# A change to a kernel

A Trainium2 kernel in raw Bass. Each change is traced through the code before it is run; then its result is given, and at the end why.

## The inputs

From the reference program:

~~~python
D_MODEL = 1024
BATCH = 1
SEQ = 512
DEPTH = 1
MEM_LEN = 256
DN_ALPHA = (2 * DEPTH) ** 0.25
DN_BETA = (8 * DEPTH) ** -0.25
LN_EPS = 1e-5
NEG = -1e30
FORCE = 1e9
RET_HEADS = 4
RET_DIM = D_MODEL // 2 // RET_HEADS
RET_CHUNK = 128
RET_ROPE_BASE = 10000.0
NSA_HEADS = 8
NSA_KV_GROUPS = 2
NSA_HPG = NSA_HEADS // NSA_KV_GROUPS
NSA_DIM = D_MODEL // 2 // NSA_HEADS
CMP_LEN = 32
CMP_STRIDE = 16
CMP_HIDDEN = 256
SEL_LEN = 64
SEL_TOPK = 16
WIN = 512
Q_BLOCK = 128
ROPE_THETA = 500000.0
ROPE_DIMS = NSA_DIM // 4
RET_WIDTH = RET_HEADS * RET_DIM
NSA_WIDTH = NSA_HEADS * NSA_DIM
MIX_WIDTH = RET_WIDTH + NSA_WIDTH
KV_WIDTH = NSA_KV_GROUPS * NSA_DIM
IN_SIZES = [RET_WIDTH] * 4 + [NSA_WIDTH] + [KV_WIDTH] * 6 + [3 * NSA_HEADS]
IN_COLS = sum(IN_SIZES)
XATT_HEADS = 4
XATT_DIM = D_MODEL // XATT_HEADS
N_EXPERTS = 64
TOP_K = 8
N_GROUPS = 8
TOPK_GROUPS = 4
EXPERT_FF = 256
SHARED_FF = 256
ROUTED_SCALE = 2.5
MOE_BLOCK = 128
~~~

The reference program's inputs, by name, type and shape:

~~~text
x: float32 [1, 512, 1024]
mem: float32 [1, 256, 1024]
positions: int32 [1, 512]
w_in: float32 [1, 1024, 3352]
cmp_pe_k: float32 [1, 32, 64]
cmp_pe_v: float32 [1, 32, 64]
cmp_w1_k: float32 [1, 2048, 256]
cmp_w2_k: float32 [1, 256, 64]
cmp_w1_v: float32 [1, 2048, 256]
cmp_w2_v: float32 [1, 256, 64]
w_out: float32 [1, 1024, 1024]
ln1_g: float32 [1, 1024]
ln1_b: float32 [1, 1024]
w_xq: float32 [1, 1024, 1024]
w_xkv: float32 [1, 1024, 2048]
w_xo: float32 [1, 1024, 1024]
ln2_g: float32 [1, 1024]
ln2_b: float32 [1, 1024]
w_router: float32 [1, 1024, 64]
router_bias: float32 [1, 64]
w_gate: float32 [1, 64, 1024, 256]
w_up: float32 [1, 64, 1024, 256]
w_down: float32 [1, 64, 256, 1024]
ws_gate: float32 [1, 1024, 256]
ws_up: float32 [1, 1024, 256]
ws_down: float32 [1, 256, 1024]
ln3_g: float32 [1, 1024]
ln3_b: float32 [1, 1024]
~~~

## The kernel

This version passes the check below. Parts that the changes do not touch are left out, as marked.

~~~python
from contextlib import ExitStack
import numpy as np
import concourse.bass as bass
from concourse import mybir
F32 = mybir.dt.float32
BF16 = mybir.dt.bfloat16
I32 = mybir.dt.int32
U32 = mybir.dt.uint32
ALU = mybir.AluOpType
ACT = mybir.ActivationFunctionType
AX = mybir.AxisListType
DS = bass.DynSlice
P = 128
T = 512
D = 1024
TT = T // P
KD = D // P
MEM = 256
ALPHA = 2.0 ** 0.25
EPS = 1e-5
NEG = -1e30
RH, RD = 4, 128
NH, NG, ND = 8, 2, 64
HPG = NH // NG
NCMP, CMP_LEN, CMP_STRIDE, CMP_HID = 31, 32, 16, 256
RROT, NROT = RD // 2, 8
NFREQ = RROT + NROT
XH = 4
NE, TOPK, GROUPS, TOPG, FF = 64, 8, 8, 4, 256
EPG = NE // GROUPS
SCALE_W = 2.5
BLK = 128
# ... lines 33 to 36 left out
OOB = 8192.0
C_ID, C_CAUS, C_INV, C_EPS = 0, 128, 256, 256 + NFREQ
NC_A = C_EPS + 4
NC_B = TT * NCMP * 2
R_TRI, R_ONE, R_IOTA, R_TRI64, R_TOK = 0, 128, 256, 384, 448
NC_R = R_TOK + 2 * TT
# ... lines 43 to 67 left out
class Units:
    def __init__(self, names):
        self.at = {name: n for n, name in enumerate(names)}
        self.n = len(names)
    def no(self, *name):
        return self.at[name if len(name) > 1 else name[0]]
W_COLS = [512] * 6 + [280]
PROJ = Units([("in", c, t) for c in range(7) for t in range(TT)]
# ... lines 76 to 81 left out
TRAN = Units([("x", t, j) for t in range(TT) for j in range(2)]
# ... lines 83 to 94 left out
             + [("sh", t) for t in range(TT)])
SCORE = Units([("ret", h, k) for h in range(RH) for k in range(TT)]
              + [("hid", j) for j in range(2)] + [("kvc", 0)]
# ... lines 98 to 104 stand in the diff
          + [("out", 0), ("out", 1), ("xq", 0), ("xq", 1), ("xo", 0), ("xo", 1), ("sgu", 0), ("sdn", 0)])
SLOT = [n % 4 for n in range(len(CHUNKS))]
SLOT[-1] = 2
# ... lines 108 to 113 left out
def build(nc, io, out):
    ctx = ExitStack()
    base = (nc.sbuf_base + 31) // 32 * 32
    KB = 1024
    def at(name, shape, dt, offset):
        return nc.alloc_sbuf_tensor_at(name, shape, dt, offset=base + offset)
    def sem(name):
        return ctx.enter_context(nc.semaphore(name))
    O_RING, O_DOWN, O_X, O_A, O_B, O_C, O_D, O_E, O_F = (k * KB for k in (0, 64, 96, 112, 128, 144, 160, 176, 200))
    ring = [at(f"ring{s}", [P, 4096], F32, O_RING + s * 16 * KB) for s in range(4)]
    xres = at("xres", [P, TT, D], F32, O_X)
# ... lines 125 to 159 left out
    probx = [at(f"probx{b}", [P, MEM], F32, O_E + (8 + b) * KB) for b in range(2)]
    lng = at("lng", [P, 2, D], F32, O_D + 8 * KB)
    x2T = at("x2T", [P, KD, T], F32, O_B)
# ... lines 163 to 171 stand in the diff
    hot8 = at("hot8", [P, TOPK, NE], F32, O_D + 3 * KB)
    hot8w = at("hot8w", [P, TOPK, NE], F32, O_D + 5 * KB)
    maskt = at("maskt", [P, TT, NE], F32, O_A)
    gtop = at("gtop", [P, TT, GROUPS, 8], F32, O_A + 1 * KB)
    rsmall = at("rsmall", [P, 1024], F32, O_A + 2 * KB)
    wdown = [at(f"wdown{b}", [P, 2, D], F32, O_DOWN + b * 8 * KB) for b in range(2)]
    xg = [at(f"xg{b}", [P, D], F32, O_DOWN + (16 + 4 * b) * KB) for b in range(2)]
    ysb = [at(f"ysb{b}", [P, D], F32, O_DOWN + (24 + 4 * b) * KB) for b in range(2)]
# ... lines 180 to 182 left out
    eactT = at("eactT", [P, 2, BLK], F32, O_E + 6 * KB)
    onehot = at("onehot", [P, TT, BLK], BF16, O_E + 7 * KB)
    posm = at("posm", [P, TT, NE], F32, O_E + 8 * KB)
    krank = at("krank", [P, TT, NE], F32, O_E + 9 * KB)
    info = at("info", [P, TT, 4], BF16, O_E + 10 * KB)
    wtop = at("wtop", [P, TT, TOPK], F32, O_E + 10 * KB + 64)
# ... lines 189 to 194 left out
    scur = [at(f"scur{b}", [P, 1], I32, O_E + 12 * KB + 192 + 32 * b) for b in range(2)]
    first_down = at("first_down", [P, 8], F32, O_E + 12 * KB + 384)
    smid = [at(f"smid{b}", [P, 1], I32, O_E + 12 * KB + 320 + 32 * b) for b in range(2)]
    gfl = at("gfl", [P, 1], F32, O_E + 12 * KB + 256)
    mcon = at("mcon", [P, BLK], F32, O_E + 12 * KB + 512)
    lng3 = at("lng3", [P, 2, D], F32, O_E + 14 * KB)
# ... lines 201 to 209 left out
    stat = at("stat", [P, 4, 6], F32, O_F + 6080)
    mv = at("mv", [P, TT, 2], F32, O_F + 6208)
    std = at("std", [P, TT], F32, O_F + 6240)
# ... lines 213 to 221 left out
    eps = c1[:, C_EPS:C_EPS + 1]
    def pair(name):
        return [ctx.enter_context(nc.psum_tensor(f"{name}{b}", [P, 512], F32)) for b in range(2)]
    pp, tp, sp_, op = pair("proj"), pair("tran"), pair("score"), pair("outp")
    x2_dram = nc.dram_tensor("x2_rows", [T, D], F32, kind="Internal").ap()
    y_dram = nc.dram_tensor("y_rows", [T * TOPK, D], F32, kind="Internal").ap()
    x_in = [sem(f"x_in{t}") for t in range(TT)]
    const_in, decay_in, mem_loaded, cmp_in, ln_in = (sem(n) for n in ("const_in", "decay_in", "mem_loaded", "cmp_in", "ln_in"))
    pe_in, route_in = sem("pe_in"), sem("route_in")
    loaded = [sem(f"loaded{s}") for s in range(4)]
    proj_done, tran_done, score_done, outp_done = (sem(n) for n in ("proj_done", "tran_done", "score_done", "outp_done"))
    proj_free, tran_free, score_free, outp_free = ([sem(f"{n}_free{b}") for b in range(2)] for n in ("proj", "tran", "score", "outp"))
    dve_step, act_step = sem("dve_step"), sem("act_step")
    angles_ready, tables_ready = sem("angles_ready"), sem("tables_ready")
    staged, raw_staged = sem("staged"), sem("raw_staged")
    sig_read = sem("sig_read")
    gates_ready = sem("gates_ready")
    rets_ready, rstd_asked, rstd_ready, oret_ready = (sem(n) for n in ("rets_ready", "rstd_asked", "rstd_ready", "oret_ready"))
    zeros_ready, pv_done, smid_ready, loop_step = (sem(n) for n in ("zeros_ready", "pv_done", "smid_ready", "loop_step"))
    sp_turn = sem("sp_turn")
    pool_turn = sem("pool_turn")
    ab_ready, hid_ready, kvcmp_ready = sem("ab_ready"), sem("hid_ready"), sem("kvcmp_ready")
    pc_asked, pc_exp, pc_ready = sem("pc_asked"), sem("pc_exp"), sem("pc_ready")
    max_ready, exp_ready, prob_ready = sem("max_ready"), sem("exp_ready"), sem("prob_ready")
    var_ready, std_ready = sem("var_ready"), sem("std_ready")
# ... lines 247 to 253 stand in the diff
    hot_ready, idx_done, idx_ready = sem("hot_ready"), sem("idx_done"), sem("idx_ready")
    gathered = [sem(f"gathered{b}") for b in range(2)]
    scattered = [sem(f"scattered{b}") for b in range(2)]
    xgT_done, xgT_a, xgT_d = sem("xgT_done"), sem("xgT_a"), sem("xgT_d")
    h_done, egate_ready, eact_ready, eT_done, eT_ready = (sem(n) for n in ("h_done", "egate_ready", "eact_ready", "eT_done", "eT_ready"))
    y_done, y_act, y_dve = sem("y_done"), sem("y_act"), sem("y_dve")
    list_ready, moe_set = sem("list_ready"), sem("moe_set")
    y_in = [[sem(f"y_in{b}{i}") for i in range(2)] for b in range(2)]
    sum_done, fin_ready, out_saved = sem("sum_done"), sem("fin_ready"), sem("out_saved")
    def wait_done(eng, units, done, *name):
        eng.wait_ge(done, units.no(*name) + 1)
    def chunk_view(slot, blocks, cols):
        return ring[slot][:, 0:blocks * cols].rearrange("p (k n) -> p k n", k=blocks)
    def chunk_parts(name):
        kind, c = name
        n = CHUNK_NO[name]
        kp = lambda w: w.rearrange("(k p) n -> p k n", p=P)
        if kind == "in":
            v = chunk_view(SLOT[n], KD, W_COLS[c])
            return v, [(v, kp(io["w_in"][:, 512 * c:512 * c + W_COLS[c]]))]
        if kind == "w1":
            v = chunk_view(SLOT[n], 16, CMP_HID)
            return v, [(v, kp(io["cmp_w1_k" if c == 0 else "cmp_w1_v"]))]
        if kind == "sgu":
            v = ring[SLOT[n]][:, :].rearrange("p (g k n) -> p g k n", g=2, k=KD)
            return v, [(v[:, 0], kp(io["ws_gate"])), (v[:, 1], kp(io["ws_up"]))]
        if kind == "sdn":
            v = chunk_view(SLOT[n], 2, D)
            return v, [(v, kp(io["ws_down"]))]
        w = {"xkv": "w_xkv", "out": "w_out", "xq": "w_xq", "xo": "w_xo"}[kind]
        v = chunk_view(SLOT[n], KD, 512)
        return v, [(v, kp(io[w][:, 512 * c:512 * c + 512]))]
    def chunk_loaded(name):
        n = CHUNK_NO[name]
        return loaded[SLOT[n]], 16 * sum(len(chunk_parts(CHUNKS[m])[1]) for m in range(n + 1) if SLOT[m] == SLOT[n])
    def chunk_used(name):
        kind, c = name
        if kind == "w1":
            return score_done, SCORE.no("hid", c) + 1
        last = {"in": ("in", c, TT - 1), "xkv": ("xk", 4 * c + 3) if c < 2 else ("xv", 1, c - 2),
                "out": ("out", TT - 1, 1), "xq": ("xq", 4 * c + 3), "xo": ("xo", TT - 1, 1),
                "sgu": ("sgu", TT - 1), "sdn": ("sdn", TT - 1, 1)}[kind]
# ... lines 296 to 353 left out
    def _(pool):
        with nc.allow_non_contiguous_dma(reason="a few small rows"):
# ... lines 356 to 358 left out
            pool.dma_start(mem_in[:, :, :], io["mem"].rearrange("(m p) n -> p m n", p=P)).then_inc(mem_loaded, 16)
            for j, w in enumerate(("cmp_pe_k", "cmp_pe_v")):
                pool.dma_start(pe2[:, j, :], io[w].rearrange("(l h) d -> (h d) l", h=2)).then_inc(pe_in, 16)
            pool.dma_start(ccmp[:, :, :, :], io["c_cmp"].rearrange("p (a t c) -> p a t c", a=2, t=TT)).then_inc(pe_in, 16)
            pool.wait_ge(outp_done, OUTP.no("ret", RH - 1) + 1)
            for j in range(2):
                pool.dma_start(w2k[:, :, j, :], io["cmp_w2_k"].rearrange("(k p) d -> p k d", p=P)).then_inc(cmp_in, 16)
            pool.dma_start(w2v[:, :, :], io["cmp_w2_v"].rearrange("(k p) d -> p k d", p=P)).then_inc(cmp_in, 16)
            def load_norm(dst, n):
                for j, w in enumerate(("g", "b")):
                    src = io[f"ln{n}_{w}"].rearrange("(o n) -> o n", o=1).to_broadcast([P, D])
                    pool.dma_start(dst[:, j, :], src).then_inc(ln_in, 16)
            pool.wait_ge(score_done, SCORE.no("hid", 1) + 1)
# ... lines 372 to 385 stand in the diff
            pool.indirect_dma_start(out=xg[b][:, :], out_offset=None, in_=x2_dram[:, :],
                                    in_offset=bass.IndirectOffsetOnAxis(ap=gidx[b][:, 0:1], axis=0),
                                    bounds_check=T - 1, oob_is_err=False).then_inc(gathered[b], 16)
        def scatter(b):
            pool.indirect_dma_start(out=y_dram[:, :],
                                    out_offset=bass.IndirectOffsetOnAxis(ap=scur[b][:, 0:1], axis=0),
                                    in_=ysb[b][:, :], in_offset=None,
                                    bounds_check=T * TOPK - 1, oob_is_err=False).then_inc(scattered[b], 16)
# ... lines 394 to 418 left out
    def _(pe):
        mm, count = nc.tensor.matmul, {"p": 0, "t": 0, "s": 0, "o": 0}
        def take(key, units, free, name):
            n = units.no(*name)
            assert n == count[key], (name, n, count[key])
            count[key] += 1
            if n >= 2:
                pe.wait_ge(free[n % 2], n // 2)
            return n % 2
        def transposes(name, parts):
            b = take("t", TRAN, tran_free, name)
            for src, dst in parts:
                rows = src.shape[0]
                last = nc.tensor.transpose(dst(tp[b]), src, ident[0:rows, 0:rows])
            last.then_inc(tran_done, 1)
        def four(src, blocks):
            return [(src[:, k * P:(k + 1) * P], lambda bank, j=j: bank[:, j * P:(j + 1) * P])
                    for j, k in enumerate(blocks)]
# ... lines 437 to 441 left out
        def proj_chunk(c, after=None):
# ... lines 443 to 586 left out
        def att_pv(n):
# ... lines 588 to 605 left out
            if h % 2 == 1 and br == 1:
                last.then_inc(outp_done, 1)
            else:
                last.then_inc(pv_done, 1)
        for n in range(len(ATT) + LAG + 2):
            if n < len(ATT):
                att_scores(n)
            if LAG <= n < len(ATT) + LAG:
# ... lines 614 to 619 stand in the diff
        for b in range(2):
            pe.wait_ge(outp_free[b], (RH + NH // 2) // 2)
        for t in range(TT):
            for n in range(2):
                b = take("p", PROJ, proj_free, ("out", t, n))
# ... lines 625 to 639 stand in the diff
            for d in range(4):
                b = take("p", PROJ, proj_free, ("xq", 4 * c + d))
                for k in range(KD):
                    last = mm(pp[b][:, :], w[:, k, d * P:(d + 1) * P], x1T[:, k, :], start=(k == 0), stop=(k == KD - 1))
                last.then_inc(proj_done, 1)
        for d in range(KD - 2, KD):
            m = PROJ.no("xq", d)
            pe.wait_ge(proj_free[m % 2], m // 2 + 1)
# ... lines 648 to 671 left out
                x_pv((n - LAG - 1) // TT)
        w = [chunk_parts(("xo", n))[0] for n in range(2)]
        for n in range(2):
# ... lines 675 to 707 stand in the diff
                b = take("p", PROJ, proj_free, ("sdn", t, n))
                for k in range(2):
# ... lines 710 to 717 stand in the diff
                mm(sp_[b][:, t * NE:(t + 1) * NE], tri if u == t else one, maskt[:, u, :], start=(u == 0), stop=(u == t))
# ... lines 719 to 738 stand in the diff
            return last
        def rows_T(b):
# ... lines 741 to 749 left out
        for b in range(2):
            pe.wait_ge(hot_ready, b + 1)
# ... lines 752 to 763 stand in the diff
            for b in range(2):
                pe.wait_ge(e_gu_in[b], j * 32 + 32)
# ... lines 766 to 789 left out
    def _(act):
        steps = [0]
        def link(ins):
            steps[0] += 1
            ins.then_inc(act_step, 1)
            act.wait_ge(act_step, steps[0])
        def take(units, done, free, *name):
            wait_done(act, units, done, *name)
            return units.no(*name) % 2
        def copy_T(name, dst, src=None, scale=1.0):
            b = take(TRAN, tran_done, tran_free, *name)
            src = src(tp[b]) if src else tp[b][:, :].rearrange("p (k t) -> p k t", k=4)
# ... lines 802 to 912 left out
        for n in range(len(ATT) + LAG):
            if n < len(ATT):
# ... lines 915 to 919 left out
                nc.scalar.activation(prob[n % 2][:, 0:(q + 1) * P], sp_[b][:, 0:(q + 1) * P], ACT.Exp,
                                     bias=nmax[:, n % 2, 0:1], accum_out=rsum[:, n % 2, 0:1]).then_inc(exp_ready, 1)
# ... lines 922 to 930 left out
        def norm_std(which):
            for t in range(TT):
                act.wait_ge(var_ready, TT * which + t + 1)
                nc.scalar.activation(std[:, t:t + 1], mv[:, t, 1:2], ACT.Sqrt, bias=eps).then_inc(std_ready, 1)
                if which < 2 and t >= 1:
                    norm_T(which, t - 1)
            if which < 2:
                norm_T(which, TT - 1)
        def norm_T(which, t):
            kind, dst = (("x1", x1T), ("x2", x2T))[which]
            for j in range(2):
                copy_T((kind, t, j), dst[:, 4 * j:4 * j + 4, t * P:(t + 1) * P])
# ... lines 943 to 951 left out
        for n in range(len(XU) + LAG):
            if n < len(XU):
                b = SCORE.no("x", *XU[n]) % 2
                act.wait_ge(xmax_ready, n + 1)
                if n >= 2:
                    wait_done(act, TRAN, tran_done, "px", *XU[n - 2])
                nc.scalar.activation(probx[n % 2][:, :], sp_[b][:, 0:MEM], ACT.Exp, bias=nmax[:, n % 2, 0:1],
                                     accum_out=rsum[:, n % 2, 0:1]).then_inc(xexp_ready, 1)
            if n >= LAG:
                h, t = XU[n - LAG]
                if t == 0 and h >= 2:
                    wait_done(act, OUTP, outp_done, "x", h - 2, 1)
                copy_T(("px", h, t), PX[h % 2][:, :, t * P:(t + 1) * P], part(2))
# ... lines 965 to 981 stand in the diff
        def y_half(b, j):
            act.wait_ge(y_done, j * 2 + (2 - b))
            act.wait_ge(scattered[b], j * 16 + 16)
            nc.scalar.activation(ysb[b][:, 0:512], op[0][:, :], ACT.Copy).then_inc(y_act, 1)
        act.wait_ge(moe_set, 7)
        act.sem_inc(eT_ready, 1)
        act.sem_inc(y_act, 1)
# ... lines 989 to 1005 left out
    def _(dve):
        V = nc.vector
        steps = [0]
        def mark(ins):
            steps[0] += 1
            return ins.then_inc(dve_step, 1)
        def link(ins=None):
            if ins is not None:
                mark(ins)
            dve.wait_ge(dve_step, steps[0])
# ... lines 1016 to 1029 left out
        for s in range(2):
            flat = turns[:, s, :, :].rearrange("p t f -> p (t f)")
            src = ang[:, :, :].rearrange("p t f -> p (t f)")
            for a in (A1, A2, A3):
                link(V.scalar_tensor_tensor(out=flat, in0=n_turns[:, s, :], scalar=-a, in1=src, op0=ALU.mult, op1=ALU.add))
                src = flat
# ... lines 1036 to 1051 left out
        for c in range(2):
            for t in range(TT):
# ... lines 1054 to 1059 left out
                for s in range(2):
                    tb = tab[:, s, t, 0:RROT].rearrange("p (o f) -> p o f", o=1).to_broadcast([P, 2 * RH, RROT])
                    ins = V.tensor_tensor(rott[:, s, :].rearrange("p (h f) -> p h f", f=RROT), src, tb, ALU.mult)
# ... lines 1063 to 1145 left out
        for j in range(2):
            for half in range(2):
                lo = ND * half
                for g in range(NG):
                    src = kvcT[lo:lo + ND, 2 * j + g, :]
                    last_c = V
                    for part in range(2):
# ... lines 1153 to 1155 left out
                        ins = V.tensor_tensor(ab[lo:lo + ND, j, 8 * part:8 * part + 8, g, :], blk, pe_v, ALU.add)
# ... lines 1157 to 1160 left out
        for t in range(TT):
# ... lines 1162 to 1164 left out
            bc = lambda a, n: ccmp[:, a, t, :].rearrange("p (o c) -> p o c", o=1).to_broadcast([P, n, NCMP])
            wide = lambda x: x.rearrange("p (h o) -> p h o", o=1).to_broadcast([P, NH, NCMP])
# ... lines 1167 to 1188 left out
        for n in range(len(ATT)):
            q = ATT[n][3]
            b = SCORE.no("att", n) % 2
            wait_done(dve, SCORE, score_done, "att", n)
            diag = sp_[b][:, q * P:(q + 1) * P]
            link(V.tensor_tensor(diag, diag, causal, ALU.add))
            V.tensor_reduce(nmax[:, n % 2, 0:1], sp_[b][:, 0:(q + 1) * P], AX.X, ALU.max, negate=True).then_inc(max_ready, 1)
# ... lines 1196 to 1213 stand in the diff
            dve.wait_ge(std_ready, TT * which + t + 1)
            dve.wait_ge(var_ready, TT * which + t + 1)
            link(V.reciprocal(rinv[:, 0, t:t + 1], std[:, t:t + 1]))
            link(V.tensor_scalar(x, x, mv[:, t, 0:1], rinv[:, 0, t:t + 1], ALU.subtract, ALU.mult))
            dve.wait_ge(ln_in, ln_values)
            link(V.tensor_tensor(x, x, gains[:, 0, :], ALU.mult))
# ... lines 1220 to 1226 stand in the diff
            link(V.reciprocal(rinv[:, n % 2, 0:1], rsum[:, n % 2, 0:1]))
            V.tensor_scalar(probx[n % 2][:, :], probx[n % 2][:, :], rinv[:, n % 2, 0:1], None, ALU.mult)\
                .then_inc(xprob_ready, 1)
        XU = [(h, t) for h in range(XH) for t in range(TT)]
        for n in range(len(XU)):
            b = SCORE.no("x", *XU[n]) % 2
            wait_done(dve, SCORE, score_done, "x", *XU[n])
            V.tensor_reduce(nmax[:, n % 2, 0:1], sp_[b][:, 0:MEM], AX.X, ALU.max, negate=True).then_inc(xmax_ready, 1)
# ... lines 1235 to 1306 stand in the diff
        link(V.tensor_tensor(posm[:, :, :], sp_[b][:, 0:TT * NE].rearrange("p (t e) -> p t e", t=TT), tmpa[:, :, :], ALU.add))
        ecol, etmp = rsmall[0:NE, 512:513], rsmall[0:NE, 513:516]
        for i in range(3):
            mark(V.tensor_scalar(etmp[:, i:i + 1], sp_[b][0:NE, 384:385], float(BLK * (i + 1)), None, ALU.is_gt))
        link()
# ... lines 1312 to 1317 stand in the diff
        mark(V.tensor_copy(cum, sp_[b][0:NE, 0:1]))
        link(V.tensor_copy(n_extra, sp_[b][:, 1:2]))
# ... lines 1320 to 1325 stand in the diff
        mark(V.memset(boff[:, 0:NE], 0.0))
        link(V.tensor_scalar(itab[:, NE:ITEMS], sp_[b][:, 0:EXTRA], float(NE - 1), None, ALU.min))
        bx = boff[:, NE:ITEMS]
# ... lines 1329 to 1333 left out
        dve.sem_inc(score_free[b], 1)
# ... lines 1335 to 1337 left out
        link(V.tensor_scalar(half_n, half_n, M, M, ALU.add, ALU.subtract))
        mark(V.tensor_copy(itabi[:, ITEMS:ITEMS + 1], half_n))
        mark(V.tensor_copy(info[:, :, 0], rcon[:, R_TOK:R_TOK + TT]))
# ... lines 1341 to 1353 stand in the diff
            dve.wait_ge(loop_step, when)
        def one_hot(e, item, when):
            V.tensor_copy(info[:, :, 2], krank[:, :, e])
            chain(V.tensor_scalar(rel[:, :], posm[:, :, e], boff[:, item], None, ALU.subtract), when)
            V.tensor_tensor(onehot[:, :, :], iota_b,
# ... lines 1359 to 1365 stand in the diff
                                   op0=ALU.mult, op1=ALU.add).then_inc(idx_ready, 1)
        def half_T():
            V.tensor_copy(xgT[:, 4:8, :], tp[1][:, :].rearrange("p (k t) -> p k t", k=4)).then_inc(xgT_d, 1)
        dve.wait_ge(list_ready, 1)
        for b in range(2):
# ... lines 1371 to 1378 stand in the diff
            dve.wait_ge(y_done, j * 2 + (2 - b))
            V.tensor_copy(ysb[b][:, 512:1024], op[1][:, :]).then_inc(y_dve, 1)
        dve.sem_inc(y_dve, 1)
# ... lines 1382 to 1402 left out
        for t in range(TT):
            x = xres[:, t, :]
            for k in range(TOPK):
# ... lines 1406 to 1408 left out
                link(V.scalar_tensor_tensor(out=x, in0=yb[t % 2][:, k, :], scalar=wtop[:, t, k:k + 1], in1=x,
                                            op0=ALU.mult, op1=ALU.add))
                if k % (TOPK // 2) == TOPK // 2 - 1:
                    dve.sem_inc(sum_done, 1)
            for n in range(2):
                mark(V.bn_stats(stat[:, n, :], xres[:, t, n * 512:(n + 1) * 512]))
            link()
            norm_rows(2, t, lng3, 96)
    ctx.close()
_INS = ["x", "mem", "positions", "w_in", "cmp_pe_k", "cmp_pe_v", "cmp_w1_k", "cmp_w2_k", "cmp_w1_v", "cmp_w2_v",
        "w_out", "ln1_g", "ln1_b", "w_xq", "w_xkv", "w_xo", "ln2_g", "ln2_b", "w_router", "router_bias",
        "w_gate", "w_up", "w_down", "ws_gate", "ws_up", "ws_down", "ln3_g", "ln3_b"]
def kernel(**inputs):
    import numpy as _np
# ... lines 1423 to 1427 left out
    io = {n[3:]: nc.dram_tensor(n, a.shape, mybir.dt.from_np(a.dtype), kind="ExternalInput").ap()
# ... lines 1429 to 1433 left out
~~~

## The check

Each version is built for the chip and then run in the instruction-level simulator with its race detector on. The run must end, and the outputs must be finite and agree with the reference within bounds. A version can fail by a data race, a semaphore race, a deadlock, NaN or inf, wrong values, a read of memory that it has not written, or a refusal by the build. The simulator fills memory that was never written with NaN and refuses most reads of bytes that still belong to an earlier tile.

## Change 1, to the kernel above

~~~diff
--- before.py
+++ after.py
@@ -98,7 +98,7 @@
               + [("sc", t, a) for t in range(TT) for a in range(2)]
               + [("att", n) for n in range(len(ATT))]
               + [("x", h, t) for h in range(XH) for t in range(TT)]
-              + [("logit", 0), ("pos", 0), ("extra", 0), ("cum", 0), ("item", 0)])
+              + [("logit", t) for t in range(TT)] + [("pos", 0), ("extra", 0), ("cum", 0)])
 OUTP = Units([("ret", h) for h in range(RH)] + [("nsa", pr) for pr in range(NH // 2)]
              + [("x", h, d) for h in range(XH) for d in range(2)])
 CHUNKS = ([("in", c) for c in range(7)] + [("w1", 0), ("w1", 1)] + [("xkv", c) for c in range(4)]
@@ -163,9 +163,9 @@
     sgate = at("sgate", [P, FF], F32, O_C)
     sact = at("sact", [P, TT, FF], F32, O_C + 1 * KB)
     sactT = at("sactT", [P, 2, T], F32, O_C + 5 * KB)
-    wrt = at("wrt", [P, KD, NE], F32, O_C + 9 * KB)
-    rcon = at("rcon", [P, NC_R], F32, O_C + 11 * KB)
-    rbias = at("rbias", [P, NE], F32, O_C + 13 * KB)
+    wrt = at("wrt", [P, KD, NE], F32, O_E + 22 * KB)
+    rcon = at("rcon", [P, NC_R], F32, O_A + 6 * KB)
+    rbias = at("rbias", [P, NE], F32, O_A + 8 * KB)
     score = at("score", [P, TT, NE], F32, O_D)
     biased = at("biased", [P, TT, NE], F32, O_D + 1 * KB)
     tmpa = at("tmpa", [P, TT, NE], F32, O_D + 2 * KB)
@@ -247,7 +247,7 @@
     ln_ready = sem("ln_ready")
     xmax_ready, xexp_ready, xprob_ready = sem("xmax_ready"), sem("xexp_ready"), sem("xprob_ready")
     sgate_ready, sact_ready = sem("sgate_ready"), sem("sact_ready")
-    score_sig, mask_ready, extra_ready, item_ready = (sem(n) for n in ("score_sig", "mask_ready", "extra_ready", "item_ready"))
+    score_sig, mask_ready, extra_ready = (sem(n) for n in ("score_sig", "mask_ready", "extra_ready"))
     x2_saved = sem("x2_saved")
     e_gu_in = [sem(f"e_gu_in{b}") for b in range(2)]
     e_dn_in = [sem(f"e_dn_in{b}") for b in range(2)]
@@ -372,14 +372,15 @@
             load_norm(lng, 1)
             pool.wait_ge(ln_ready, TT)
             load_norm(lng, 2)
-            pool.wait_ge(ln_ready, 2 * TT)
             pool.dma_start(wrt[:, :, :], io["w_router"].rearrange("(k p) n -> p k n", p=P)).then_inc(route_in, 16)
+            pool.dma_start(mcon[:, :], io["c_route"][:, R_IOTA:R_IOTA + BLK]).then_inc(route_in, 16)
+            load_norm(lng3, 3)
+            pool.wait_ge(outp_done, OUTP.n)
             pool.dma_start(rcon[:, :], io["c_route"]).then_inc(route_in, 16)
-            pool.dma_start(mcon[:, :], io["c_route"][:, R_IOTA:R_IOTA + BLK]).then_inc(route_in, 16)
             pool.dma_start(rbias[:, :], io["router_bias"].rearrange("(o n) -> o n", o=1).to_broadcast([P, NE]))\
                 .then_inc(route_in, 16)
-            load_norm(lng3, 3)
-        for t in range(TT):
+        for t in range(TT):
+            pool.wait_ge(ln_ready, TT + t + 1)
             pool.dma_start(x2_dram[t * P:(t + 1) * P, :], xres[:, t, :]).then_inc(x2_saved, 16)
         pool.wait_ge(x2_saved, 16 * TT)
         def gather(b):
@@ -614,6 +615,14 @@
                 att_T(n - LAG)
             if n >= LAG + 2 and (n - LAG - 2) % TT == TT - 1:
                 att_pv(n - LAG - 2)
+        def norm_T(which, kind, t):
+            pe.wait_ge(ln_ready, TT * which + t + 1)
+            for j in range(2):
+                transposes((kind, t, j), four(xres[:, t, :], range(4 * j, 4 * j + 4)))
+        def norm_copied(kind, t):
+            for j in range(2):
+                m = TRAN.no(kind, t, j)
+                pe.wait_ge(tran_free[m % 2], m // 2 + 1)
         w = [chunk_parts(("out", n))[0] for n in range(2)]
         for n in range(2):
             pe.wait_ge(*chunk_loaded(("out", n)))
@@ -625,15 +634,9 @@
                 for k in range(KD):
                     last = mm(pp[b][:, :], mixT[:, k, t * P:(t + 1) * P], w[n][:, k, :], start=(k == 0), stop=(k == KD - 1))
                 last.then_inc(proj_done, 1)
-        def norm_T(which, kind):
-            for t in range(TT):
-                pe.wait_ge(ln_ready, TT * which + t + 1)
-                for j in range(2):
-                    transposes((kind, t, j), four(xres[:, t, :], range(4 * j, 4 * j + 4)))
-            for j in range(2):
-                m = TRAN.no(kind, TT - 1, j)
-                pe.wait_ge(tran_free[m % 2], m // 2 + 1)
-        norm_T(0, "x1")
+        for t in range(TT):
+            norm_T(0, "x1", t)
+        norm_copied("x1", TT - 1)
         for c in range(2):
             w = chunk_parts(("xq", c))[0]
             pe.wait_ge(*chunk_loaded(("xq", c)))
@@ -675,33 +678,33 @@
             pe.wait_ge(*chunk_loaded(("xo", n)))
         for b in range(2):
             pe.wait_ge(outp_free[b], OUTP.n // 2)
-        for t in range(TT):
+        def x_output(t):
             for n in range(2):
                 b = take("p", PROJ, proj_free, ("xo", t, n))
                 for k in range(KD):
                     last = mm(pp[b][:, :], xoT[:, k, t * P:(t + 1) * P], w[n][:, k, :], start=(k == 0), stop=(k == KD - 1))
                 last.then_inc(proj_done, 1)
-        norm_T(1, "x2")
-        pe.wait_ge(route_in, 64)
-        b = take("s", SCORE, score_free, ("logit", 0))
-        for t in range(TT):
+        def logits(t):
+            norm_copied("x2", t)
+            if t == 0:
+                pe.wait_ge(route_in, 64)
+            b = take("s", SCORE, score_free, ("logit", t))
             for k in range(KD):
-                last = mm(sp_[b][:, t * NE:(t + 1) * NE], x2T[:, k, t * P:(t + 1) * P], wrt[:, k, :],
-                          start=(k == 0), stop=(k == KD - 1))
-        last.then_inc(score_done, 1)
-        w = chunk_parts(("sgu", 0))[0]
-        pe.wait_ge(*chunk_loaded(("sgu", 0)))
+                last = mm(sp_[b][:, 0:NE], x2T[:, k, t * P:(t + 1) * P], wrt[:, k, :], start=(k == 0), stop=(k == KD - 1))
+            last.then_inc(score_done, 1)
+        wg = chunk_parts(("sgu", 0))[0]
         wd = chunk_parts(("sdn", 0))[0]
-        for t in range(TT):
+        def shared_up(t):
+            if t == 0:
+                pe.wait_ge(*chunk_loaded(("sgu", 0)))
             b = take("p", PROJ, proj_free, ("sgu", t))
             for k in range(KD):
-                last = mm(pp[b][:, :], x2T[:, k, t * P:(t + 1) * P], w[:, :, k, :], start=(k == 0), stop=(k == KD - 1))
+                last = mm(pp[b][:, :], x2T[:, k, t * P:(t + 1) * P], wg[:, :, k, :], start=(k == 0), stop=(k == KD - 1))
             last.then_inc(proj_done, 1)
-        for t in range(TT):
+        def shared_T(t):
             pe.wait_ge(sact_ready, t + 1)
             transposes(("sh", t), four(sact[:, t, :], range(2)))
-        pe.wait_ge(*chunk_loaded(("sdn", 0)))
-        for t in range(TT):
+        def shared_down(t):
             m = TRAN.no("sh", t)
             pe.wait_ge(tran_free[m % 2], m // 2 + 1)
             for n in range(2):
@@ -710,8 +713,23 @@
                     last = mm(pp[b][:, :], sactT[:, k, t * P:(t + 1) * P], wd[:, k, n * 512:(n + 1) * 512],
                               start=(k == 0), stop=(k == 1))
                 last.then_inc(proj_done, 1)
+        for t in range(TT):
+            x_output(t)
+            if 1 <= t < TT - 1:
+                norm_T(1, "x2", t - 1)
+                logits(t - 1)
+        norm_T(1, "x2", TT - 2)
+        shared_up(0)
+        logits(TT - 2)
+        norm_T(1, "x2", TT - 1)
+        shared_up(1)
+        logits(TT - 1)
+        shared_up(2)
+        shared_T(0)
+        shared_up(3)
+        shared_T(1)
         tri, one = rcon[:, R_TRI:R_TRI + P], rcon[:, R_ONE:R_ONE + P]
-        pe.wait_ge(mask_ready, 1)
+        pe.wait_ge(mask_ready, TT)
         b = take("s", SCORE, score_free, ("pos", 0))
         for t in range(TT):
             for u in range(t + 1):
@@ -719,20 +737,24 @@
         for u in range(TT):
             last = mm(sp_[b][0:NE, 384:385], maskt[:, u, :], one[:, 0:1], start=(u == 0), stop=(u == TT - 1))
         last.then_inc(score_done, 1)
+        shared_T(2)
+        shared_T(3)
+        pe.wait_ge(*chunk_loaded(("sdn", 0)))
+        shared_down(0)
         pe.wait_ge(extra_ready, 1)
         b = take("s", SCORE, score_free, ("extra", 0))
         ecol = rsmall[0:NE, 512:513]
         mm(sp_[b][0:NE, 0:1], rcon[0:NE, R_TRI64:R_TRI64 + NE], ecol, start=True, stop=True)
         mm(sp_[b][:, 1:2], rcon[0:NE, R_ONE:R_ONE + P], ecol, start=True, stop=True).then_inc(score_done, 1)
+        shared_down(1)
         pe.wait_ge(extra_ready, 2)
         b = take("s", SCORE, score_free, ("cum", 0))
         ended = rsmall[0:NE, 640:640 + EXTRA]
         mm(sp_[b][:, 0:EXTRA], rcon[0:NE, R_ONE:R_ONE + P], ended, start=True, stop=True)
         mm(sp_[b][:, 64:64 + EXTRA], rsmall[0:NE, 768:768 + P], ended, start=True, stop=True).then_inc(score_done, 1)
+        shared_down(2)
         gu = [ring[b][:, :].rearrange("p (g k n) -> p g k n", g=2, k=KD) for b in range(2)]
-        hps, ips, yps = pp[0], pp[1], op
-        eTps = sp_[0]
-        idx_ps = pp[1]
+        hps, yps, eTps, idx_ps = pp[0], op, sp_[0], sp_[1]
         def number_rows():
             for t in range(TT):
                 last = mm(idx_ps[:, 0:4], onehot[:, t, :], info[:, t, :], start=(t == 0), stop=(t == TT - 1))
@@ -752,12 +774,16 @@
             if b == 1:
                 pe.wait_ge(idx_ready, 1)
             else:
-                pe.wait_ge(proj_free[0], PROJ.n // 2)
-                pe.wait_ge(proj_free[1], PROJ.n // 2)
+                for i in range(2):
+                    pe.wait_ge(score_free[i], (SCORE.n + 1 - i) // 2)
             number_rows().then_inc(idx_done, 1)
+            if b == 0:
+                shared_down(3)
         pe.wait_ge(gathered[0], 16)
         rows_T(0).then_inc(xgT_done, 1)
         pe.wait_ge(e_dn_in[1], 32)
+        for b in range(2):
+            pe.wait_ge(proj_free[b], PROJ.n // 2)
         pe.wait_ge(list_ready, 1)
         pairs = pe.value_load(itabi[0:1, ITEMS:ITEMS + 1], min_val=NE // 2, max_val=(NE + MAX_EXTRA + 1) // 2)
         with pe.Fori(0, pairs) as j:
@@ -965,17 +991,37 @@
                 if t == 1 and h >= 1:
                     x_out(h - 1)
         x_out(XH - 1)
-        norm_std(1)
-        b = take(SCORE, score_done, score_free, "logit", 0)
-        nc.scalar.activation(score[:, :, :], sp_[b][:, 0:TT * NE].rearrange("p (t e) -> p t e", t=TT), ACT.Sigmoid)\
-            .then_inc(score_sig, 1)
-        for t in range(TT):
+        def std_of(which, t):
+            act.wait_ge(var_ready, TT * which + t + 1)
+            nc.scalar.activation(std[:, t:t + 1], mv[:, t, 1:2], ACT.Sqrt, bias=eps).then_inc(std_ready, 1)
+        def router_score(t):
+            b = take(SCORE, score_done, score_free, "logit", t)
+            nc.scalar.activation(score[:, t, :], sp_[b][:, 0:NE], ACT.Sigmoid).then_inc(score_sig, 1)
+            act.wait_ge(score_sig, t + 1)
+            act.sem_inc(score_free[b], 1)
+        def shared_gate(t):
             b = take(PROJ, proj_done, proj_free, "sgu", t)
             if t >= 1:
                 act.wait_ge(sact_ready, t)
             nc.scalar.activation(sgate[:, :], pp[b][:, 0:FF], ACT.Silu).then_inc(sgate_ready, 1)
-        for t in range(TT):
+        def shared_T(t):
             copy_T(("sh", t), sactT[:, :, t * P:(t + 1) * P], part(2))
+        for t in range(TT):
+            std_of(1, t)
+            if 1 <= t < TT - 1:
+                norm_T(1, t - 1)
+                router_score(t - 1)
+        norm_T(1, TT - 2)
+        shared_gate(0)
+        router_score(TT - 2)
+        norm_T(1, TT - 1)
+        shared_gate(1)
+        router_score(TT - 1)
+        shared_gate(2)
+        shared_T(0)
+        shared_gate(3)
+        for t in range(1, TT):
+            shared_T(t)
         def half_T():
             nc.scalar.activation(xgT[:, 0:4, :], tp[0][:, :].rearrange("p (k t) -> p k t", k=4), ACT.Copy)\
                 .then_inc(xgT_a, 1)
@@ -1196,18 +1242,16 @@
             if n >= 1:
                 scale_prob(n - 1)
         scale_prob(len(ATT) - 1)
-        def add_norm(which, kind, gains, ln_values):
-            for t in range(TT):
-                x = xres[:, t, :]
-                for n in range(2):
-                    b = PROJ.no(kind, t, n) % 2
-                    wait_done(dve, PROJ, proj_done, kind, t, n)
-                    half = xres[:, t, n * 512:(n + 1) * 512]
-                    link(V.scalar_tensor_tensor(out=half, in0=half, scalar=ALPHA, in1=pp[b][:, :], op0=ALU.mult, op1=ALU.add))
-                    dve.sem_inc(proj_free[b], 1)
-                    mark(V.bn_stats(stat[:, n, :], half))
-                link()
-                norm_rows(which, t, gains, ln_values)
+        def add_norm(which, kind, gains, ln_values, t):
+            for n in range(2):
+                b = PROJ.no(kind, t, n) % 2
+                wait_done(dve, PROJ, proj_done, kind, t, n)
+                half = xres[:, t, n * 512:(n + 1) * 512]
+                link(V.scalar_tensor_tensor(out=half, in0=half, scalar=ALPHA, in1=pp[b][:, :], op0=ALU.mult, op1=ALU.add))
+                dve.sem_inc(proj_free[b], 1)
+                mark(V.bn_stats(stat[:, n, :], half))
+            link()
+            norm_rows(which, t, gains, ln_values)
         def norm_rows(which, t, gains, ln_values):
             x = xres[:, t, :]
             V.bn_aggr(mv[:, t, :], stat[:, 0:2, :].rearrange("p a b -> p (a b)")).then_inc(var_ready, 1)
@@ -1220,7 +1264,8 @@
             done = ln_ready if which < 2 else fin_ready
             V.tensor_tensor(x, x, gains[:, 1, :], ALU.add).then_inc(done, 1)
             dve.wait_ge(done, (TT * which if which < 2 else 0) + t + 1)
-        add_norm(0, "out", lng, 32)
+        for t in range(TT):
+            add_norm(0, "out", lng, 32, t)
         def scale_x(n):
             dve.wait_ge(xexp_ready, n + 1)
             dve.sem_inc(score_free[SCORE.no("x", *XU[n]) % 2], 1)
@@ -1235,72 +1280,74 @@
             if n >= 1:
                 scale_x(n - 1)
         scale_x(len(XU) - 1)
-        add_norm(1, "xo", lng, 64)
+        for b in range(2):
+            V.memset(xg[b][:, :], 0.0).then_inc(moe_set, 1)
+            V.memset(ysb[b][:, :], 0.0).then_inc(moe_set, 1)
+            mark(V.memset(smid[b][:, :], int(OOB) * TOPK))
+            V.memset(scur[b][:, :], int(OOB) * TOPK).then_inc(moe_set, 1)
+        dve.wait_ge(outp_done, OUTP.n)
+        link(V.memset(eactT[:, :, :], 0.0))
+        dve.sem_inc(moe_set, 1)
         bc = lambda x, shape, pat, **kw: x.rearrange(pat, **kw).to_broadcast(shape)
-        dve.wait_ge(route_in, 64)
-        dve.wait_ge(score_sig, 1)
-        dve.sem_inc(score_free[SCORE.no("logit", 0) % 2], 1)
-        link(V.tensor_tensor(biased[:, :, :], score[:, :, :], bc(rbias[:, :], [P, TT, NE], "p (o e) -> p o e", o=1), ALU.add))
-        for t in range(TT):
+        iota64, iota8 = rcon[:, R_IOTA:R_IOTA + NE], rcon[:, R_IOTA:R_IOTA + TOPK]
+        def route(t):
+            col = lambda i: rsmall[:, i * 8:(i + 1) * 8]
+            gs, gsort, gok, gpen, top, tidf = (col(i) for i in range(6))
+            tidx = col(6).bitcast(U32)
+            ws = rsmall[:, 56:57]
+            dve.wait_ge(score_sig, t + 1)
+            link(V.tensor_tensor(biased[:, t, :], score[:, t, :], rbias[:, :], ALU.add))
             for g in range(GROUPS):
                 mark(V.max(gtop[:, t, g, :], biased[:, t, g * EPG:(g + 1) * EPG]))
-        link()
-        gs = rsmall[:, 0:TT * GROUPS].rearrange("p (t g) -> p t g", t=TT)
-        gsort = rsmall[:, 32:64].rearrange("p (t g) -> p t g", t=TT)
-        gok = rsmall[:, 64:96].rearrange("p (t g) -> p t g", t=TT)
-        gpen = rsmall[:, 96:128].rearrange("p (t g) -> p t g", t=TT)
-        link(V.tensor_tensor(gs, gtop[:, :, :, 0], gtop[:, :, :, 1], ALU.add))
-        for t in range(TT):
-            mark(V.max(gsort[:, t, :], gs[:, t, :]))
-        link()
-        for t in range(TT):
-            mark(V.tensor_scalar(gok[:, t, :], gs[:, t, :], gsort[:, t, TOPG - 1:TOPG], None, ALU.is_ge))
-        link()
-        link(V.tensor_scalar(gpen, gok, -1.0, -NEG, ALU.add, ALU.mult))
-        m4 = lambda x: x.rearrange("p t (g e) -> p (t g) e", g=GROUPS)
-        wide = lambda x: x.rearrange("p t (g o) -> p (t g) o", o=1).to_broadcast([P, TT * GROUPS, EPG])
-        link(V.tensor_tensor(m4(tmpa[:, :, :]), m4(biased[:, :, :]), wide(gok), ALU.mult))
-        link(V.tensor_tensor(m4(tmpa[:, :, :]), m4(tmpa[:, :, :]), wide(gpen), ALU.add))
-        top = rsmall[:, 128:160].rearrange("p (t k) -> p t k", t=TT)
-        tidx = rsmall[:, 160:192].bitcast(U32).rearrange("p (t k) -> p t k", t=TT)
-        tidf = rsmall[:, 192:224].rearrange("p (t k) -> p t k", t=TT)
-        for t in range(TT):
-            mark(V.max(top[:, t, :], tmpa[:, t, :]))
-        link()
-        for t in range(TT):
-            mark(V.max_index(tidx[:, t, :], top[:, t, :], tmpa[:, t, :]))
-        link()
-        link(V.tensor_copy(tidf, tidx))
-        iota64, iota8 = rcon[:, R_IOTA:R_IOTA + NE], rcon[:, R_IOTA:R_IOTA + TOPK]
-        for t in range(TT):
+            link()
+            link(V.tensor_tensor(gs, gtop[:, t, :, 0], gtop[:, t, :, 1], ALU.add))
+            link(V.max(gsort, gs))
+            link(V.tensor_scalar(gok, gs, gsort[:, TOPG - 1:TOPG], None, ALU.is_ge))
+            link(V.tensor_scalar(gpen, gok, -1.0, -NEG, ALU.add, ALU.mult))
+            m3 = lambda x: x.rearrange("p (g e) -> p g e", g=GROUPS)
+            wide = lambda x: x.rearrange("p (g o) -> p g o", o=1).to_broadcast([P, GROUPS, EPG])
+            link(V.tensor_tensor(m3(tmpa[:, t, :]), m3(biased[:, t, :]), wide(gok), ALU.mult))
+            link(V.tensor_tensor(m3(tmpa[:, t, :]), m3(tmpa[:, t, :]), wide(gpen), ALU.add))
+            link(V.max(top, tmpa[:, t, :]))
+            link(V.max_index(tidx, top, tmpa[:, t, :]))
+            link(V.tensor_copy(tidf, tidx))
             sh = [P, TOPK, NE]
             link(V.tensor_tensor(hot8[:, :, :], bc(iota64, sh, "p (o e) -> p o e", o=1),
-                                 bc(tidf[:, t, :], sh, "p (k o) -> p k o", o=1), ALU.is_equal))
-            mark(V.tensor_reduce(maskt[:, t, :], hot8[:, :, :].rearrange("p k e -> p e k"), AX.X, ALU.add))
+                                 bc(tidf, sh, "p (k o) -> p k o", o=1), ALU.is_equal))
+            V.tensor_reduce(maskt[:, t, :], hot8[:, :, :].rearrange("p k e -> p e k"), AX.X, ALU.add).then_inc(mask_ready, 1)
             link(V.tensor_tensor(hot8w[:, :, :], hot8[:, :, :], bc(score[:, t, :], sh, "p (o e) -> p o e", o=1), ALU.mult))
             link(V.tensor_reduce(wtop[:, t, :], hot8w[:, :, :], AX.X, ALU.add))
             link(V.tensor_tensor(hot8w[:, :, :], hot8[:, :, :], bc(iota8, sh, "p (k o) -> p k o", o=1), ALU.mult))
-            link(V.tensor_reduce(krank[:, t, :], hot8w[:, :, :].rearrange("p k e -> p e k"), AX.X, ALU.add))
-        dve.sem_inc(mask_ready, 1)
-        ws = rsmall[:, 224:228]
-        link(V.tensor_reduce(ws, wtop[:, :, :], AX.X, ALU.add))
-        link(V.reciprocal(ws, ws))
-        link(V.tensor_scalar(ws, ws, SCALE_W, None, ALU.mult))
-        link(V.tensor_tensor(wtop[:, :, :], wtop[:, :, :], bc(ws, [P, TT, TOPK], "p (t o) -> p t o", o=1), ALU.mult))
-        for t in range(TT):
+            mark(V.tensor_reduce(krank[:, t, :], hot8w[:, :, :].rearrange("p k e -> p e k"), AX.X, ALU.add))
+            link(V.tensor_reduce(ws, wtop[:, t, :], AX.X, ALU.add))
+            link(V.reciprocal(ws, ws))
+            link(V.tensor_scalar(wtop[:, t, :], wtop[:, t, :], ws, SCALE_W, ALU.mult, ALU.mult))
+        def shared_act(t):
             b = PROJ.no("sgu", t) % 2
             dve.wait_ge(sgate_ready, t + 1)
             V.tensor_tensor(sact[:, t, :], sgate[:, :], pp[b][:, FF:2 * FF], ALU.mult).then_inc(sact_ready, 1)
             dve.wait_ge(sact_ready, t + 1)
             dve.sem_inc(proj_free[b], 1)
-        dve.wait_ge(x2_saved, 16 * TT)
-        for t in range(TT):
+        def shared_add(t):
+            dve.wait_ge(x2_saved, 16 * TT)
             for n in range(2):
                 b = PROJ.no("sdn", t, n) % 2
                 wait_done(dve, PROJ, proj_done, "sdn", t, n)
                 half = xres[:, t, n * 512:(n + 1) * 512]
                 link(V.scalar_tensor_tensor(out=half, in0=half, scalar=ALPHA, in1=pp[b][:, :], op0=ALU.mult, op1=ALU.add))
                 dve.sem_inc(proj_free[b], 1)
+        for t in range(TT):
+            add_norm(1, "xo", lng, 64, t)
+            if t == 0:
+                dve.wait_ge(route_in, 64)
+            if 1 <= t < TT - 1:
+                route(t - 1)
+        shared_act(0)
+        route(TT - 2)
+        shared_act(1)
+        route(TT - 1)
+        shared_act(2)
+        shared_act(3)
         wait_done(dve, SCORE, score_done, "pos", 0)
         b = SCORE.no("pos", 0) % 2
         link(V.tensor_scalar(tmpa[:, :, :], maskt[:, :, :], -1.0, FAR, ALU.add, ALU.mult))
@@ -1312,6 +1359,7 @@
         dve.sem_inc(score_free[b], 1)
         link(V.tensor_reduce(ecol, etmp, AX.X, ALU.add))
         V.tensor_copy(rsmall[0:NE, 768:768 + P], ecol.to_broadcast([NE, P])).then_inc(extra_ready, 1)
+        shared_add(0)
         wait_done(dve, SCORE, score_done, "extra", 0)
         b = SCORE.no("extra", 0) % 2
         cum, n_extra = rsmall[0:NE, 516:517], rsmall[:, 517:518]
@@ -1320,6 +1368,7 @@
         dve.sem_inc(score_free[b], 1)
         V.tensor_scalar(rsmall[0:NE, 640:640 + EXTRA], rcon[0:NE, R_IOTA:R_IOTA + EXTRA], cum, None, ALU.is_ge)\
             .then_inc(extra_ready, 1)
+        shared_add(1)
         wait_done(dve, SCORE, score_done, "cum", 0)
         b = SCORE.no("cum", 0) % 2
         mark(V.tensor_copy(itab[:, 0:NE], rcon[:, R_IOTA:R_IOTA + NE]))
@@ -1341,13 +1390,6 @@
         link(V.tensor_copy(info[:, :, 1], rcon[:, R_TOK + TT:R_TOK + 2 * TT]))
         link(V.memset(info[:, :, 3:4], 0.0))
         dve.sem_inc(list_ready, 1)
-        for b in range(2):
-            V.memset(xg[b][:, :], 0.0).then_inc(moe_set, 1)
-            V.memset(ysb[b][:, :], 0.0).then_inc(moe_set, 1)
-            mark(V.memset(smid[b][:, :], int(OOB) * TOPK))
-            V.memset(scur[b][:, :], int(OOB) * TOPK).then_inc(moe_set, 1)
-        link(V.memset(eactT[:, :, :], 0.0))
-        dve.sem_inc(moe_set, 1)
         iota_b = mcon[:, :].rearrange("p (o s) -> p o s", o=1).to_broadcast([P, TT, BLK])
         def chain(ins, when):
             ins.then_inc(loop_step, 1)
@@ -1359,7 +1401,7 @@
                             rel[:, :].rearrange("p (t o) -> p t o", o=1).to_broadcast([P, TT, BLK]), ALU.is_equal)\
                 .then_inc(hot_ready, 1)
         def row_numbers(b, when):
-            i = pp[1]
+            i = sp_[1]
             chain(V.tensor_scalar(gfl[:, :], i[:, 0:1], OOB, i[:, 1:2], ALU.add, ALU.add), when)
             V.tensor_copy(gidx[b][:, :], gfl[:, :])
             V.scalar_tensor_tensor(out=snext[b][:, :], in0=gfl[:, :], scalar=float(TOPK), in1=i[:, 2:3],
@@ -1371,8 +1413,11 @@
             if b == 1:
                 dve.wait_ge(idx_done, 1)
             one_hot(slice(b, b + 1), slice(b, b + 1), 2 * b + 1)
+            if b == 0:
+                shared_add(2)
             dve.wait_ge(idx_done, b + 1)
             row_numbers(b, 2 * b + 2)
+        shared_add(3)
         def y_half(b, j):
             dve.wait_ge(scattered[b], j * 16 + 16)
             V.tensor_copy(scur[b][:, :], smid[b][:, :])
~~~

### Trace

1. The hunks in order.
- SCORE tail becomes logit 0..3, pos, extra, cum.
- wrt moves to O_E+22K, rcon to O_A+6K, rbias to O_A+8K.
- item_ready is dropped.
- Pool loses the wait `ln_ready, 2 * TT`. It loads wrt, mcon and lng3 earlier, then rcon and rbias behind `outp_done`, and saves x2 per tile.
- PE's norm_T becomes per tile, and xo, logits and the shared expert interleave. Row numbers move to sp_[1].
- ACT gets std_of, router_score, shared_gate and shared_T.
- DVE's add_norm and route become per tile, shared_add is spread out, the MoE memsets move earlier, and row_numbers reads sp_[1].

2. Unit orders. PE takes logit 0,1,2,3, pos, extra, cum, matching SCORE. For PROJ: xo(0..3), then sgu 0,1,2,3, then sdn 0,1,2,3, with sdn(3) inside the b=0 trip. For TRAN: x2 tiles 0,1,2,3, then sh 0..3. The printed ends of the lists agree, so the assert in `take` has no printed reason to fire.

3. Sizes. wrt is 8*64*4 = 2048 B, at O_E 22K..24K. lng3 is 8 KB, at 14K..22K, so the two touch without overlap, and O_F starts at O_E+24K. rsmall is 4 KB, at O_A 2K..6K. rcon is 456*4 = 1824 B, at 6K..7.8K. rbias is 256 B at 8K. The new places do not overlap among themselves. Their older tenants stand in lines left out (125 to 159), so nothing is claimed about them.

4. Is x2T (O_B) written while xo still reads? ACT's norm_T(1,0) now copies before x_output(2). The address of xoT is left out. The old code held loads into O_C until `ln_ready, 2 * TT`, which fits xoT at O_C. sgate, sact and sactT at O_C are written only after proj_done of sgu 0, which PE issues after x_output(3), and matmuls complete in program order. The printed lines show no clash.

5. Does the interleave deadlock?
- PE t=1: x_output(1), norm_T(0) needs ln_ready TT+1, logits(0) needs the copies.
- ACT: std_of 0, std_of 1, norm_T(1,0), router_score(0).
- DVE: add_norm 0, add_norm 1, route(0), which needs score_sig 1.
- At t=2, PE issues x_output(2), whose banks DVE freed in add_norm 1, and then norm_T(1).
- At t=3, x_output(3) needs add_norm 2, which DVE reaches after route(0). ACT reaches std_of(2) after router_score(0).
- Tail: PE norm_T(2), up(0), logits(2), norm_T(3), up(1), logits(3), up(2). ACT follows the same order, with gate(1) waiting for sact_ready 1. DVE does act(0) first, then route(2).
- up(3) needs act(1), which precedes route(3). mask_ready reaches 4 without further PE work beyond logits(3).
No cycle.

6. Lower tail. PE issues down(0) before waiting extra_ready 1; DVE raises extra_ready 1 before shared_add(0). down(1) precedes extra_ready 2, and DVE sends that before shared_add(1). down(2) needs the banks of sdn(1), freed by shared_add(1). In the b=0 trip PE numbers rows and then down(3) needs shared_add(2), which DVE runs before waiting idx_done 1. DVE's shared_add(3) then finds sdn(3). It closes.

7. PSUM. idx_ps is sp_[1]. PE waits `score_free[i], (SCORE.n + 1 - i) // 2` for both banks, which is the number of units on each, so cum and extra are read out first. pp[0] is reused as hps after both `proj_free` waits. ACT reads a logit bank alone; it frees the bank only after waiting its own score_sig. sgu banks are read by ACT and then by DVE through sgate_ready. No two engines share a bank at once.

8. DVE details. maskt's reduce raises mask_ready instead of dve_step. Who on DVE reads maskt next? tmpa's op, after score_done of pos, and that follows mask_ready 4. hot8 is rewritten in the next route after many linked ops of the strict FIFO queue. `top` and `tidx` are 8 wide, and each is linked before use. rbias and rcon are covered by `route_in, 64`, which is all four DMAs (4*16).

9. moe_set: two trips of three plus one gives 7, as ACT waits. eactT waits for outp_done. xg and ysb at O_DOWN+16K..32K do not, and their earlier tenants are left out.

10. x2 saves: tile t waits ln_ready 4+t+1, and shared_add waits `x2_saved, 16 * TT` before altering xres. Transposes of xres come before sdn on PE. Closed.

11. The block that lost a wait on Pool: `load_norm(lng, 2)`, wrt, mcon, `load_norm(lng3, 3)`. Each load_norm issues two DMAs, each `.then_inc(ln_in, 16)`. Values: ln1 takes ln_in to 32, ln2 to 64, ln3 to 96. DVE waits `ln_in, 64` in norm_rows(1, t) before multiplying by gains[:, 0, :]. Can ln3's increments meet that wait? Before the change, Pool held at `ln_ready, 2 * TT`, and ln_ready gets there only after DVE has passed the wait for 64 in every tile. Now no wait on Pool stands between the ln2 pair and the ln3 pair; `outp_done` comes after. Four DMAs on one semaphore are in flight.

12. Does the single queue order them? The Trainium skill's DMA page says each DMA issued from Pool posts +1 from each of 16 engines that finish independently, that nothing orders DMAs across engines, and that two in flight on one semaphore let an earlier count pass too soon. From 32, the ln2 pair owes 32. If engine 15 lags by its two increments while engines 0 to 14 have finished ln2 (30) and one of ln3 (up to 15 more), ln_in passes 64 with part of lng unwritten. Issue order on Pool does not repair this.

13. Does another edge close it? DVE reaches the wait for 64 after cross attention and the xo projection, so in time the loads have long landed. That is timing, not order. No printed wait joins the ln2 loads before ln3 is issued. DVE waits for route_in 64 only after add_norm(1, ..., 0), and that is another semaphore. So the wait for 64 can be met by different increments.

14. Weighing. Unit orders, deadlock, banks and counts close. Unseen tenants of O_DOWN, O_E and O_A remain a smaller risk. The fault found is the shared ln_in count, which exists in the program whatever the timing, though with ordinary timing the values would come out right. The forecast is that the race detector reports a semaphore race on ln_in at the wait for 64; the doubt is whether it treats DMAs of one queue as finishing in order.

Verdict before the run: it fails with a semaphore race (chance of passing: 30 in 100).

### Result

The version failed with a semaphore race.

~~~text
SemaphoreRace: DVE (I-4687) waits for semaphore $108 ln_in >= 64, which can be met by Pool (I-339) (incremented it to 48), Pool (I-340) (incremented it to 64) and also by Pool (I-343) (incremented it to 80), Pool (I-344) (incremented it to 96): on hardware the wait may pass after either.
~~~

## Trying a fix

Steps 11 to 13 found it: Pool I-343 and I-344 are the `load_norm(lng3, 3)` pair that can help meet the DVE wait `ln_in >= 64`. A repair must order that pair after the counted loads; a Pool wait for 64 does so without waiting for the normalisation.

~~~diff
--- before.py
+++ after.py
@@ -375,4 +375,5 @@
             pool.dma_start(wrt[:, :, :], io["w_router"].rearrange("(k p) n -> p k n", p=P)).then_inc(route_in, 16)
             pool.dma_start(mcon[:, :], io["c_route"][:, R_IOTA:R_IOTA + BLK]).then_inc(route_in, 16)
+            pool.wait_ge(ln_in, 64)
             load_norm(lng3, 3)
             pool.wait_ge(outp_done, OUTP.n)
~~~

Before the new wait only the first four norm loads are issued, 4*16 = 64, so it needs all of them, and the lng3 pair is ordered after every increment that DVE counts. It depends only on DMAs already issued, so it adds no cycle. The total stays 96 for the last normalisation. The risk left is a hidden clash from the moved buffers or the early memsets, whose earlier tenants are in lines left out. Chance of passing: 80 in 100.

The patched version passed the check.

The run confirms that the race on `ln_in` is gone and shows no other fault in the simulator; the patched version was not run on a chip. The patch cures the fault. Pool now issues the `lng3` pair, `rcon`, `rbias` and the x2 saves only once the `ln2` pair has landed. The try's "must" is too strict: increments ordered after the DVE waits for 64 are safe too. That is the order that `load_norm(lng3, 3)` would get below the loop that waits `ln_ready, TT + t + 1`; this placement was not run.

## Why change 1 failed

The deciding rule is in the message and in the Trainium skill's DMA page: engines finish independently, so with two DMAs in flight on one semaphore, a later one's increments can fill an earlier one's count. In the passing kernel the Pool wait that the change removed kept them apart.

On a chip the wait could pass with part of `lng` not landed, giving wrong norm gains. The cross attention and xo work before it makes that rare in time, but orders nothing; not run.

The trace in hindsight. The forecast was right. Step 11 decided it, by asking whether the `ln3` increments can meet the wait for 64 once the Pool wait is gone. Step 12 gave the arithmetic: 32 + 30 + 15 = 77, above 64, with engine 15 still owing its part. Step 13 excluded another edge. These three steps hold.

The message settles step 14's doubt whether the detector trusts Pool queue order for these increments of `ln_in`: it does not. Steps 3, 4 and 9 touched on left-out addresses; step 4's "which fits xoT at O_C" is a guess. The patched version, which keeps those placements, shows no fault there in the simulator.

To carry over. When a change removes or moves a wait between DMAs that count on one semaphore, check that the later DMAs are issued only after every wait for an intermediate total that is not already covered by an earlier wait of its engine is passed, or after the increments that it counts have all arrived; issue order on the queue does not ensure it.
